# Transformer block with causal attention, pooling, spatial gating and final norm

A Trainium2 kernel in Tile, and a series of changes to it. Each change is traced through the code, then its result is given.

The kernel runs one block over 512 tokens of width 1024. The weights in `stream` arrive through `fetch` by DMA into three `raw` slots; `cut` has ScalarE copy a high part into `hi`, a pending entry in `lows` has VectorE subtract the low part into `lo`, and each chunk of a product with them is three matmuls into a PSUM bank. `attention()` is a generator over 32 pairs of head and query block: `scores`, `lowest`, `powers`, `normalise`, `turn` (transposes into the head's `ph` and `pl`) and `weigh`. `tick` advances it by 1.12 calls after each group of projection matmuls, along with the chains in `side`. The code enters `tc.manual_schedule()`, so each engine keeps the order in which the code issues its work, and semaphores and slot waits order the engines against each other.

## The inputs

The reference program's inputs, by name, type and shape:

~~~text
x: float32 [1, 512, 1024]
p: float32 [1, 1, 512, 256]
norm_g: float32 [1, 1024]
w_in: float32 [1, 1024, 3328]
w_out: float32 [1, 1024, 1024]
rel_bias: float32 [32, 8]
pool_w: float32 [1, 4, 64, 64]
pool_scale: float32 [1, 256]
sgu_w: float32 [1, 4, 128, 128]
sgu_b: float32 [1, 4, 128]
ple_w: float32 [1, 256, 1024]
ple_gate_w: float32 [1, 1024, 1024]
final_g: float32 [1024]
~~~

## The kernel

This version passes the check below.

~~~python
import math
from contextlib import ExitStack
import numpy as np
import concourse.bass as bass
import concourse.tile as tile
from concourse import mybir
from concourse.masks import make_identity
from concourse._compat import with_exitstack
F32 = mybir.dt.float32
F32R = mybir.dt.float32r
BF16 = mybir.dt.bfloat16
AF = mybir.ActivationFunctionType
ALU = mybir.AluOpType
P = 128
S = 512
D = 1024
NT = S // P
KD = D // P
HEADS = 8
HD = 64
DP = 256
EPS = 1e-6
BIG = 1e30
WINDOWS = (2, 4, 8, 16)
TW = 640
GATES = (4, 5, 6, 7, 0, 1, 2, 3)
UNIT = 4
WARM = 9
HELD = 6
RATE = 1.12
SS_AT = 2
POOL_WAIT = (4, 12)
def bucket_ranges():
    n = np.arange(0, S)
    nf = np.maximum(n, 1).astype(np.float32)
    large = 16 + (np.log(nf / np.float32(16)) / np.float32(math.log(8.0)) * np.float32(16)).astype(np.int32)
    b = np.where(n < 16, n, np.minimum(large, 31))
    out = []
    for v in range(32):
        at = np.nonzero(b == v)[0]
        out.append((int(at[0]), int(at[-1])))
    return out
@with_exitstack
def trunk(ctx: ExitStack, tc: tile.TileContext, t: dict, out: bass.AP):
    nc = tc.nc
    pool = lambda name, **k: ctx.enter_context(tc.tile_pool(name=name, **k))
    const = pool("const", bufs=1)
    wp = pool("wp", bufs=3)
    big = pool("big", bufs=1)
    gen = pool("gen", bufs=15)
    small = pool("small", bufs=4)
    dram = pool("dram", bufs=1, space=bass.MemoryType.DRAM)
    pm = pool("pm", bufs=3, space=bass.MemoryType.PSUM)
    pa = pool("pa", bufs=5, space=bass.MemoryType.PSUM)
    ctx.enter_context(tc.manual_schedule())
    def f(ap):
        return ap.bitcast(F32)
    def bank(p, name):
        return p.tile([P, 512], F32, tag="mm" if p is pm else "at", name=name)
    def temp(name, dt=F32):
        return gen.tile([P, 512], dt, tag="t", name=name)
    def cut_into(hi, lo, raw):
        nc.scalar.activation(hi, raw, AF.Copy)
        nc.vector.tensor_tensor(lo, raw, f(hi), op=ALU.subtract)
    def three(ps, lh, ll, rh, rl, first, last):
        return [lambda: nc.tensor.matmul(ps, lh, rh, start=first, stop=False),
                lambda: nc.tensor.matmul(ps, lh, rl, start=False, stop=False),
                lambda: nc.tensor.matmul(ps, ll, rh, start=False, stop=last)]
    def go(mms, n=UNIT):
        for i, m in enumerate(mms):
            m()
            if i % n == n - 1:
                yield
    def run(mms):
        for m in mms:
            m()
    stream = ([t["wv"][c] for c in range(4)] + [t[n][m] for m in range(2) for n in ("wq", "wk")]
              + [t["wxb"][0], t["wq"][2], t["wk"][2], t["wxb"][1], t["wvc"][0], t["wvc"][1], t["wq"][3], t["wk"][3], t["wu"][0], t["wu"][1]]
              + [t["wg"][c] for c in GATES] + [t["wo"][m] for m in range(KD)] + [t["wpg"][e, c] for e in range(2) for c in range(4)])
    raws, parts, used = [], [], [0]
    def fetch(upto):
        while len(raws) < min(upto, len(stream)):
            raw = wp.tile([P, 1024], F32, tag="raw", name=f"raw_{len(raws)}")
            nc.sync.dma_start(raw, stream[len(raws)])
            raws.append(raw)
    last_parts, lows = [], []
    def flush():
        for z in lows:
            z()
        lows.clear()
    def low(hi, lo, raw):
        return lambda: nc.vector.tensor_tensor(lo, raw, f(hi), op=ALU.subtract)
    def cut(upto):
        while len(parts) < min(upto, len(stream)):
            j = len(parts)
            fetch(j + 1)
            if j >= len(stream) - 2:
                if not last_parts:
                    last_parts.extend(big.tile([P, 2, 1024], F32R, tag=n, name=f"last_{n}") for n in ("ph", "pl"))
                hi, lo = (z[:, j - len(stream) + 2, :] for z in last_parts)
            else:
                hi, lo = (wp.tile([P, 1024], F32R, tag=n, name=f"{n}_{j}") for n in ("hi", "lo"))
            nc.scalar.activation(hi, raws[j], AF.Copy)
            lows.append(low(hi, lo, raws[j]))
            parts.append((hi, lo))
    def take(n=1):
        j = used[0]
        used[0] += n
        flush()
        cut(max(j + n, j + 3))
        if j == 0 or n > 1:
            flush()
        fetch(len(parts) + 3 - len(lows))
        return parts[j] if n == 1 else parts[j:j + n]
    zero = temp("zero")
    nc.vector.memset(zero, 0.0)
    pl_raw = [wp.tile([P, 1024], F32, tag="raw", name=f"raw_{n}") for n in ("pT", "plw0", "plw1")]
    for k in range(2):
        ks = slice(k * 512, (k + 1) * 512)
        nc.sync.dma_start(pl_raw[0][:, ks], t["pT"][:, ks])
        nc.sync.dma_start(pl_raw[1][:, ks], t["plw"][0][:, ks])
    nc.sync.dma_start(pl_raw[2], t["plw"][1])
    cols = const.tile([P, 10], F32, name="cols")
    nc.sync.dma_start(cols, t["cols"])
    relT = const.tile([HEADS, 32], F32, name="relT")
    nc.sync.dma_start(relT, t["relT"])
    xt = [big.tile([P, D], F32, tag="A", name=f"x_{j}", bufs=4) for j in range(4)]
    xk = [xt[k // 2][:, (k % 2) * 512:(k % 2 + 1) * 512] for k in range(KD)]
    for k in range(4):
        nc.sync.dma_start(xk[k], t["xT"][k])
    ident = const.tile([P, P], F32, name="ident")
    make_identity(nc, ident)
    flip = const.tile([P, P], F32, name="flip")
    nc.gpsimd.memset(flip, 0.0)
    nc.gpsimd.affine_select(flip, flip, pattern=[[1, P]], compare_op=ALU.not_equal, fill=1.0, base=-(P - 1), channel_multiplier=1)
    half = const.tile([P, 4], F32, name="half")
    nc.vector.memset(half, -0.5)
    ones = const.tile([P, 1], F32, name="ones")
    nc.vector.memset(ones, 1.0)
    warm = bank(pm, "ps_warm")
    zb = zero.bitcast(BF16)
    for _ in range(WARM):
        nc.tensor.matmul(warm, zb[:, :P], zb[:, :512], start=True, stop=True)
    tab = big.tile([HEADS, TW], F32, tag="ph", name="tab")
    nc.gpsimd.memset(tab, BIG)
    neg = const.tile([HEADS, 32], F32, name="neg")
    nc.gpsimd.tensor_scalar(neg, relT, -1.0, None, op0=ALU.mult)
    for b, (lo_d, hi_d) in enumerate(bucket_ranges()):
        n = hi_d - lo_d + 1
        a = 511 - hi_d
        nc.gpsimd.tensor_copy(tab[:, a:a + n], neg[:, b:b + 1].to_broadcast([HEADS, n]))
    tab_d = dram.tile([HEADS, TW], F32, name="tab_d")
    hth = big.tile([P, KD, S], F32R, tag="acth", name="hn_hi")
    htl = big.tile([P, KD, S], F32R, tag="actl", name="hn_lo")
    def gain(k):
        nc.scalar.activation(hth[:, k, :], xk[k], AF.Copy, scale=cols[:, k:k + 1])
        nc.vector.scalar_tensor_tensor(htl[:, k, :], xk[k], cols[:, k:k + 1], f(hth[:, k, :]), op0=ALU.mult, op1=ALU.subtract)
    pth, ptl = (wp.tile([P, 1024], F32R, tag=n, name=f"{n}_pT") for n in ("hi", "lo"))
    wh0, wl0 = (wp.tile([P, 1024], F32R, tag=n, name=f"{n}_plw0") for n in ("hi", "lo"))
    wh1, wl1 = (wp.tile([P, 1024], F32R, tag=n, name=f"{n}_plw1") for n in ("hi", "lo"))
    ple = [big.tile([P, D], F32, tag="ple", name=f"ple_{i}", bufs=4) for i in range(NT)]
    def ple_mm(ps, i, k, wh, wl):
        c = slice(k * 512 + i * P, k * 512 + (i + 1) * P)
        ks = slice(k * 512, (k + 1) * 512)
        run(three(ps, pth[:, c], ptl[:, c], wh[:, ks], wl[:, ks], k == 0, k == 1))
    ps0 = [bank(pa, f"ps_ple0{i}") for i in range(NT)]
    for k in range(2):
        ks = slice(k * 512, (k + 1) * 512)
        cut_into(pth[:, ks], ptl[:, ks], pl_raw[0][:, ks])
        cut_into(wh0[:, ks], wl0[:, ks], pl_raw[1][:, ks])
        for i in range(NT):
            ple_mm(ps0[i], i, k, wh0, wl0)
    fetch(1)
    for k in (4, 5):
        nc.sync.dma_start(xk[k], t["xT"][k])
    fetch(2)
    for k in (6, 7):
        nc.sync.dma_start(xk[k], t["xT"][k])
    cut_into(wh1, wl1, pl_raw[2])
    fetch(3)
    nc.sync.dma_start(tab_d, tab)
    gain(0)
    gain(1)
    for i in range(NT):
        nc.scalar.activation(ple[i][:, :512], ps0[i], AF.Copy)
        if i == 1:
            cut(1)
            flush()
    gain(2)
    gain(3)
    fetch(4)
    bias = []
    for h in range(HEADS):
        b_t = big.tile([P, 512], F32, tag="B", name=f"bias_{h}", bufs=8)
        nc.sync.dma_start(b_t, bass.AP(tensor=tab_d.tensor, offset=tab_d.offset + h * TW, ap=[[1, P], [1, 512]]))
        bias.append(b_t)
    for i in range(NT):
        ps = bank(pm, f"ps_ple1{i}")
        for k in range(2):
            ple_mm(ps, i, k, wh1, wl1)
        nc.scalar.activation(ple[i][:, 512:], ps, AF.Copy)
    for k in range(4, KD):
        gain(k)
    rstd = const.tile([P, NT], F32, name="rstd")
    rbc = temp("rbc")
    sqs = temp("sqs")
    sq_t = []
    def square(k):
        sq_t.append(temp(f"sq_{k}") if k else sqs)
        nc.scalar.activation(sq_t[k], xk[k], AF.Square)
        if k:
            nc.vector.tensor_tensor(sqs, sqs, sq_t[k], op=ALU.add)
    def row_scale():
        ps = bank(pm, "ps_ss")
        for i in range(NT):
            nc.tensor.matmul(ps[:, i:i + 1], sqs[:, i * P:(i + 1) * P], ones, start=True, stop=True)
        ms = const.tile([P, NT], F32, name="ms")
        nc.vector.tensor_scalar(ms, ps[:, :NT], 1.0 / D, EPS, op0=ALU.mult, op1=ALU.add)
        nc.gpsimd.tensor_tensor(rstd, ms, half, op=ALU.pow)
    def row_scale_wide():
        ps = bank(pm, "ps_rbc")
        for i in range(NT):
            nc.tensor.matmul(ps[:, i * P:(i + 1) * P], rstd[:, i:i + 1].to_broadcast([P, P]), ident, start=True, stop=True)
        nc.scalar.activation(rbc, ps, AF.Copy)
    def rescale(k):
        hn = temp(f"hn_{k}")
        nc.vector.scalar_tensor_tensor(hn, xk[k], cols[:, k:k + 1], rbc, op0=ALU.mult, op1=ALU.mult)
        nc.scalar.activation(hth[:, k, :], hn, AF.Copy)
        return low(hth[:, k, :], htl[:, k, :], hn)
    def value(i):
        v_t = big.tile([P, D], F32R, tag="A", name=f"v_{i}", bufs=4)
        v4 = v_t.rearrange("p (m b c) -> p m b c", b=4, c=HD)
        src = vps[i].rearrange("p (m e c) -> p m e c", e=2, c=HD)
        nc.scalar.activation(v4[:, :, 0::3, :], src, AF.Copy, scale=rstd[:, i:i + 1])
        for e in range(2):
            nc.vector.scalar_tensor_tensor(v4[:, :, 1 + e, :], src[:, :, e, :], rstd[:, i:i + 1], f(v4[:, :, 3 * e, :]),
                                           op0=ALU.mult, op1=ALU.subtract)
        vst.append(v_t)
    vst = []
    vps = [bank(pa, f"ps_v{i}") for i in range(NT)]
    for k in range(KD):
        if k % 2 == 0:
            wh, wl = take()
        if k < 2:
            for z in range(4 * k, 4 * k + 4):
                square(z)
        kk = k % 2
        for i in range(NT):
            run(three(vps[i], hth[:, k, i * P:(i + 1) * P], htl[:, k, i * P:(i + 1) * P],
                      wh[:, kk * 512:(kk + 1) * 512], wl[:, kk * 512:(kk + 1) * 512], k == 0, k == KD - 1))
        if k == SS_AT:
            row_scale()
        if k == SS_AT + 1:
            row_scale_wide()
        flush()
    for k in range(KD):
        lows.append(rescale(k))
        if k:
            lows.pop(0)()
    flush()
    sg_raw = temp("sg_raw")
    nc.sync.dma_start(sg_raw, t["sgT"])
    sgb = const.tile([P, 2, P], F32, name="sgb")
    for h in range(4):
        nc.sync.dma_start(sgb[(h % 2) * HD:(h % 2 + 1) * HD, h // 2, :],
                          bass.AP(tensor=t["sgb"].tensor, offset=t["sgb"].offset + h * P, ap=[[0, HD], [1, P]]))
    pw_raw = temp("pw_raw")[:, :256].rearrange("p (m q) -> p m q", m=2)
    nc.gpsimd.memset(pw_raw, 0.0)
    for g in range(4):
        r = slice((g % 2) * HD, (g % 2 + 1) * HD)
        nc.sync.dma_start(pw_raw[r, g // 2, r], t["pw"][g])
    inv = const.tile([P, 2], F32, name="inv")
    icnt = const.tile([P, 2, 16], F32, name="icnt")
    cnt = const.tile([P, 16], F32, name="cnt")
    nc.gpsimd.iota(cnt, pattern=[[1, 16]], base=1, channel_multiplier=0, allow_small_or_imprecise_dtypes=True)
    nc.gpsimd.affine_select(sg_raw.rearrange("p (h q) -> p h q", q=P), sg_raw.rearrange("p (h q) -> p h q", q=P),
                            pattern=[[0, 4], [1, P]], compare_op=ALU.is_ge, fill=0.0, base=0, channel_multiplier=-1)
    sgh = const.tile([P, 4 * P], F32R, name="sgh")
    sgl = const.tile([P, 4 * P], F32R, name="sgl")
    pwh = const.tile([P, 2, P], F32R, name="pwh")
    pwl = const.tile([P, 2, P], F32R, name="pwl")
    def prepare():
        cut_into(sgh, sgl, sg_raw)
        cut_into(pwh, pwl, pw_raw)
        for g, w in enumerate(WINDOWS):
            r = slice((g % 2) * HD, (g % 2 + 1) * HD)
            nc.vector.memset(inv[r, g // 2:g // 2 + 1], 1.0 / w)
            nc.vector.tensor_scalar(icnt[r, g // 2, :], cnt[r], float(w), None, op0=ALU.min)
        nc.vector.reciprocal(icnt, icnt)
    qk, probs, sums, score, heads, yat = {}, {}, {}, {}, {}, {}
    def project(name):
        wh, wl = take()
        ps = bank(pm, f"ps_{name}")
        mms = []
        for k in range(KD):
            w1, w2 = wh[:, k * P:(k + 1) * P], wl[:, k * P:(k + 1) * P]
            mms += three(ps, w1, w2, hth[:, k, :], htl[:, k, :], k == 0, k == KD - 1)
        return ps, mms
    side = []
    def make_q(m):
        ps, mms = project(f"q{m}")
        yield from go(mms)
        st = [gen.tile([P, 512], F32R, tag="q", name=f"qs_{2 * m + e}", bufs=4) for e in range(2)]
        b3 = lambda ap: ap.rearrange("p (i q) -> p i q", q=P)
        r = [slice(e * HD, (e + 1) * HD) for e in range(2)]
        def chain():
            sc = -1.0 / math.sqrt(HD)
            for e in range(2):
                nc.scalar.activation(b3(st[e][r[e]]), b3(ps[r[e]])[:, :, ::-1], AF.Copy, scale=sc)
            yield
            for e in range(2):
                nc.vector.scalar_tensor_tensor(b3(st[e][r[1 - e]]), b3(ps[r[e]])[:, :, ::-1], sc, f(b3(st[e][r[e]])),
                                               op0=ALU.mult, op1=ALU.subtract)
            qk[m] = [[z] for z in st]
        side.append(chain())
    def make_k(m):
        ps, mms = project(f"k{m}")
        yield from go(mms)
        r = [slice(e * HD, (e + 1) * HD) for e in range(2)]
        def chain():
            kl = gen.tile([P, 512], F32R, tag="kl", name=f"kl_{m}", bufs=2)
            kh = [gen.tile([P, 512], F32R, tag="kh", name=f"kh_{2 * m + e}", bufs=4) for e in range(2)]
            for e in range(2):
                nc.scalar.activation(kh[e][r[e]], ps[r[e]], AF.Copy)
            yield
            for e in range(2):
                nc.vector.tensor_tensor(kl[r[e]], ps[r[e]], f(kh[e][r[e]]), op=ALU.subtract)
                nc.scalar.activation(kh[e][r[1 - e]], ps[r[e]], AF.Copy)
            for e in range(2):
                qk[m][e] += [kh[e], kl]
        side.append(chain())
    lim = 0.5 * BIG * 256.0 / math.sqrt(HD)
    def scores(h, i):
        qs, kh, kl = qk[h // 2][h % 2]
        r = slice((h % 2) * HD, (h % 2 + 1) * HD)
        n = P * (i + 1)
        nn = max(n, 256)
        ps = bank(pa, f"ps_s{h}{i}")
        iq = slice(i * P, (i + 1) * P)
        nc.tensor.matmul(ps[:, :nn], qs[:, iq], kh[:, :nn], start=True, stop=False)
        nc.tensor.matmul(ps[:, :nn], qs[r, iq], kl[r, :nn], start=False, stop=True)
        sc = gen.tile([P, 512], F32, tag="p", name=f"s_{h}{i}", bufs=6)
        st = small.tile([P, 8], F32, tag="st", name=f"st_{h}{i}", bufs=8)
        probs[h, i], sums[h, i] = sc, st
        score[h, i] = ps
        if i >= 2:
            gs = gen.tile([P, 256], BF16, tag="gs", name=f"gs_{h}{i}", bufs=2)
            nc.scalar.activation(gs, ps[:, :256], AF.Copy, accum_out=st[:, 2:3])
    def lowest(h, i):
        n = P * (i + 1)
        sc, st, ps = probs[h, i], sums[h, i], score[h, i]
        b = bias[h][:, 512 - n:]
        if i < 2:
            nc.vector.tensor_tensor_reduce(sc[:, :n], ps[:, :n], b, 1.0, 3e38, ALU.add, ALU.min, st[:, 0:1])
        else:
            nc.vector.tensor_tensor_reduce(sc[:, :256], ps[:, :256], b[:, :256], 1.0, 3e38, ALU.add, ALU.min, st[:, 3:4])
            nc.vector.tensor_tensor_reduce(sc[:, 256:n], ps[:, 256:n], b[:, 256:], 1.0, 3e38, ALU.add, ALU.min, st[:, 4:5])
            nc.vector.tensor_scalar(st[:, 5:6], st[:, 2:3], lim, 1e38, op0=ALU.is_ge, op1=ALU.mult)
            nc.vector.scalar_tensor_tensor(st[:, 0:1], st[:, 3:4], st[:, 5:6], st[:, 4:5], op0=ALU.add, op1=ALU.min)
            nc.vector.tensor_tensor(st[:, 6:7], st[:, 0:1], st[:, 5:6], op=ALU.subtract)
    def powers(h, i):
        n = P * (i + 1)
        sc, st = probs[h, i], sums[h, i]
        if i < 2:
            nc.scalar.activation(sc[:, :n], sc[:, :n], AF.Exp, bias=st[:, 0:1], scale=-1.0, accum_out=st[:, 1:2])
        else:
            nc.scalar.activation(sc[:, :256], sc[:, :256], AF.Exp, bias=st[:, 6:7], scale=-1.0, accum_out=st[:, 1:2])
            nc.scalar.activation(sc[:, 256:n], sc[:, 256:n], AF.Exp, bias=st[:, 0:1], scale=-1.0, accum_out=st[:, 7:8])
    def normalise(h, i):
        n = P * (i + 1)
        sc, st = probs[h, i], sums[h, i]
        if i >= 2:
            nc.vector.tensor_tensor(st[:, 1:2], st[:, 1:2], st[:, 7:8], op=ALU.add)
        nc.vector.reciprocal(st[:, 2:3], st[:, 1:2])
        nc.vector.tensor_scalar(sc[:, :n], sc[:, :n], st[:, 2:3], None, op0=ALU.mult)
    def turn(h, i):
        if i == 0:
            heads[h] = [big.tile([P, NT, 512], F32R, tag=n, name=f"{n}_{h}") for n in ("ph", "pl")]
            for z in heads[h]:
                nc.gpsimd.memset(f(z[:, 3, 256:384]), 0.0)
        ph, pl = heads[h]
        n = i + 1
        ps = bank(pa, f"ps_t{h}{i}")
        for j in range(n):
            nc.tensor.transpose(ps[:, j * P:(j + 1) * P], probs[h, i][:, j * P:(j + 1) * P], flip)
        src = ps[:, :n * P].rearrange("p (j q) -> p j q", q=P)
        iq = slice(i * P, (i + 1) * P)
        nc.scalar.activation(ph[:, :n, iq], src, AF.Copy)
        return low(ph[:, :n, iq], pl[:, :n, iq], src)
    def weigh(h):
        ph, pl = heads[h]
        m, e = h // 2, h % 2
        if e == 0:
            yat[m] = temp(f"y_{m}")
        y = yat[m]
        ps = bank(pa, f"ps_o{h}")
        for j in range(NT):
            a = P * min(j, 2)
            lv = vst[j][:, h * P:(h + 1) * P]
            nc.tensor.matmul(ps[:, a:], lv, ph[:, j, a:], start=(j == 0), stop=False)
            nc.tensor.matmul(ps[:, a:], lv, pl[:, j, a:], start=False, stop=(j == NT - 1))
        r = slice(e * HD, (e + 1) * HD)
        o = slice((1 - e) * HD, (2 - e) * HD)
        nc.scalar.activation(y[r], ps[o], AF.Copy)
        return lambda: nc.vector.tensor_tensor(y[r], ps[r], y[r], op=ALU.add)
    def attention():
        tiles = [(h, i) for h in range(HEADS) for i in range(NT)]
        at = lambda d: tiles[d] if 0 <= d < len(tiles) else None
        add = None
        for s in range(len(tiles) + 4):
            part = turn(*at(s - 2)) if at(s - 2) else None
            if add:
                add()
                add = None
            yield
            if at(s - 3) and s % NT == 2:
                add = weigh(at(s - 3)[0])
            if at(s):
                scores(*at(s))
            if part:
                part()
            if at(s):
                lowest(*at(s))
            if at(s - 1):
                normalise(*at(s - 1))
            yield
            if at(s):
                powers(*at(s))
            yield
    vn = {}
    def make_vn():
        w = take(2)
        for i in range(NT):
            ps = bank(pm, f"ps_vc{i}")[:, :256]
            mms = []
            for k in range(KD):
                wh, wl = w[k // 4]
                c = slice((k % 4) * 256, (k % 4 + 1) * 256)
                mms += three(ps, hth[:, k, i * P:(i + 1) * P], htl[:, k, i * P:(i + 1) * P], wh[:, c], wl[:, c], k == 0, k == KD - 1)
            yield from go(mms, 2 * UNIT)
            def chain(i=i, ps=ps):
                bs = small.tile([P, 6], F32, tag="bs", name=f"bs_{i}")
                mv = small.tile([P, 4], F32, tag="mv", name=f"mv_{i}")
                nc.vector.bn_stats(bs, ps)
                nc.vector.bn_aggr(mv[:, :2], bs)
                nc.gpsimd.tensor_scalar(mv[:, 2:3], mv[:, 1:2], EPS, None, op0=ALU.add)
                nc.gpsimd.tensor_tensor(mv[:, 3:4], mv[:, 2:3], half[:, :1], op=ALU.pow)
                yield
                yield
                v = temp(f"vn_{i}")[:, :256]
                nc.vector.tensor_scalar(v, ps, mv[:, 0:1], mv[:, 3:4], op0=ALU.subtract, op1=ALU.mult)
                vs = temp(f"vns_{i}", F32R)
                nc.scalar.activation(vs[:, :256], v, AF.Copy)
                yield
                low(vs[:, :256], vs[:, 256:], v)()
                vn[i] = (vs[:, :256], vs[:, 256:])
            side.append(chain())
    def mix(m):
        y = temp(f"y_{6 + m}")
        for half_ in range(2):
            ps = bank(pm, f"ps_sg{m}{half_}")
            for a in range(2):
                vh, vl = vn[2 * half_ + a]
                c = slice(m * P, (m + 1) * P)
                w = slice(m * 256, (m + 1) * 256)
                run(three(ps[:, a * 256:(a + 1) * 256], vh[:, c], vl[:, c], sgh[:, w], sgl[:, w], True, True))
            p4 = ps.rearrange("p (a e q) -> p a e q", a=2, e=2)
            for e in range(2):
                r = slice(e * HD, (e + 1) * HD)
                nc.vector.tensor_tensor(
                    y[r, half_ * 256:(half_ + 1) * 256].rearrange("p (a q) -> p a q", a=2), p4[r, :, e, :],
                    sgb[r, m:m + 1, :].to_broadcast([HD, 2, P]), op=ALU.add)
        yat[6 + m] = y
    def make_u(m):
        ps, mms = project(f"u{m}")
        yield from go(mms)
        mix(m)
        nc.vector.tensor_tensor(yat[6 + m], ps, yat[6 + m], op=ALU.mult)
    def pooling(m):
        ps, mms = project(f"xb{m}")
        yield from go(mms)
        def chain():
            a = temp(f"pool_x{m}")
            nc.scalar.activation(a, ps, AF.Copy)
            two = [temp(f"pool_s{m}{z}") for z in range(2)]
            w_lo, w_hi = WINDOWS[2 * m], WINDOWS[2 * m + 1]
            step, src, dst = 1, a, 0
            while 2 * step <= w_hi:
                r = slice(0, P) if 2 * step <= w_lo else slice(HD, P)
                d = two[dst]
                nc.gpsimd.tensor_tensor(d[r, step:], src[r, step:], src[r, :512 - step], op=ALU.add)
                nc.gpsimd.tensor_copy(d[r, :step], src[r, :step])
                if 2 * step > w_lo:
                    nc.gpsimd.tensor_copy(d[:HD], src[:HD])
                src, dst, step = d, 1 - dst, 2 * step
            for _ in range(POOL_WAIT[m]):
                yield
            pf = two[dst]
            nc.vector.scalar_tensor_tensor(pf[:, 16:], src[:, 16:], inv[:, m:m + 1], a[:, 16:], op0=ALU.mult, op1=ALU.subtract)
            nc.vector.tensor_tensor(pf[:, :16], src[:, :16], icnt[:, m, :], op=ALU.mult)
            nc.vector.tensor_tensor(pf[:, :16], pf[:, :16], a[:, :16], op=ALU.subtract)
            yield
            ph, pl = temp(f"pooled_h{m}", F32R), temp(f"pooled_l{m}", F32R)
            nc.scalar.activation(ph, pf, AF.Copy)
            yield
            low(ph, pl, pf)()
            yield
            ps2 = bank(pm, f"ps_pool{m}")
            run(three(ps2, pwh[:, m, :], pwl[:, m, :], ph, pl, True, True))
            y = temp(f"y_{4 + m}")
            nc.scalar.activation(y, ps2, AF.Copy, scale=cols[:, 8 + m:9 + m])
            yat[4 + m] = y
        side.append(chain())
    yh, yl = {}, {}
    y4, held, busy, credit = [], [], [], [0]
    def gate(c):
        ps, mms = project(f"g{c}")
        yield from go(mms)
        def chain():
            sg = temp(f"sg_{c}")
            if len(yh) + len(held) < HELD:
                held.append(c)
                nc.scalar.activation(sg, ps, AF.Copy)
                while busy:
                    yield
                for _ in range(GATES.index(c)):
                    yield
                nc.scalar.activation(sg, sg, AF.Silu)
            else:
                nc.scalar.activation(sg, ps, AF.Silu)
            yield
            nc.vector.tensor_tensor(sg, sg, yat[c], op=ALU.mult)
            if c >= 4:
                hi, lo = (big.tile([P, 512], F32R, tag="B", name=f"y{n}_{c}", bufs=8) for n in "hl")
            else:
                if not y4:
                    y4.extend(big.tile([P, NT, 512], F32R, tag=n, name=f"y4{n}") for n in ("ph", "pl"))
                hi, lo = y4[0][:, c, :], y4[1][:, c, :]
            nc.scalar.activation(hi, sg, AF.Copy)
            yield
            low(hi, lo, sg)()
            yh[c], yl[c] = hi, lo
        side.append(chain())
    def tick():
        flush()
        for g in list(side):
            try:
                next(g)
            except StopIteration:
                side.remove(g)
        credit[0] += RATE
        while busy and credit[0] >= 1:
            credit[0] -= 1
            try:
                next(busy[0])
            except StopIteration:
                busy.clear()
    def through(g):
        for _ in g:
            tick()
    through(make_q(0))
    prepare()
    for i in range(NT):
        value(i)
    through(make_k(0))
    while side:
        tick()
    credit[0] = 0
    busy.append(attention())
    through(make_q(1))
    through(make_k(1))
    through(pooling(0))
    through(make_q(2))
    through(make_k(2))
    through(pooling(1))
    through(make_vn())
    through(make_q(3))
    through(make_k(3))
    through(make_u(0))
    through(make_u(1))
    for c in GATES:
        through(gate(c))
    ht = []
    for j in range(4):
        h_t = big.tile([P, D], F32, tag="A", name=f"h_{j}", bufs=4)
        for z in range(2):
            nc.sync.dma_start(h_t[:, z * 512:(z + 1) * 512], t["xT"][2 * j + z])
            ht.append(h_t[:, z * 512:(z + 1) * 512])
    h2h = big.tile([P, KD, S], F32R, tag="acth", name="h_hi")
    h2l = big.tile([P, KD, S], F32R, tag="actl", name="h_lo")
    def part(m, ps, w, span):
        for c in span:
            cs = slice(c * P, (c + 1) * P)
            run(three(ps, w[0][:, cs], w[1][:, cs], yh[c], yl[c], c == GATES[0], c == GATES[-1]))
    def residual(m, ps):
        nc.vector.tensor_tensor(ht[m], ps, ht[m], op=ALU.add)
        cut_into(h2h[:, m, :], h2l[:, m, :], ht[m])
    w = take(2)
    ps = [bank(pm, f"ps_h{m}") for m in range(2)]
    for m in range(2):
        part(m, ps[m], w[m], GATES[:-1])
        while side:
            tick()
    for m in range(2):
        part(m, ps[m], w[m], GATES[-1:])
        residual(m, ps[m])
    for m in range(2, KD):
        w = take()
        ps = bank(pm, f"ps_h{m}")
        part(m, ps, w, GATES)
        flush()
        residual(m, ps)
    h2 = {(i, e): big.tile([P, 512], F32, tag="B", name=f"h2_{i}{e}", bufs=8) for e in range(2) for i in range(NT)}
    sq = const.tile([P, 4 * NT], F32, name="sq")
    def rows(i, e):
        tp = bank(pm, f"ps_hr{i}{e}")
        for k in range(4):
            nc.tensor.transpose(tp[:, k * P:(k + 1) * P], ht[4 * e + k][:, i * P:(i + 1) * P], ident)
        nc.scalar.activation(h2[i, e], tp, AF.Copy)
    def gated(i, c0, n, ps, dst, acc):
        g = temp(f"gate_{i}{c0}")[:, :n]
        nc.scalar.activation(g, ps, AF.Sigmoid)
        yield
        nc.vector.tensor_tensor(g, g, ple[i][:, c0:c0 + n], op=ALU.mult)
        nc.vector.tensor_tensor(dst, g, dst, op=ALU.add)
        yield
        junk = gen.tile([P, 512], BF16, tag="junk", name=f"fsq_{i}{c0}", bufs=2)
        nc.scalar.activation(junk[:, :n], dst, AF.Square, accum_out=acc)
    def norm(i, n):
        v1 = small.tile([P, 2], F32, tag="fv", name=f"fv_{i}")
        nc.vector.scalar_tensor_tensor(v1[:, 0:1], sq[:, 4 * i:4 * i + 1], D * EPS, sq[:, 4 * i + n:4 * i + n + 1], op0=ALU.add, op1=ALU.add)
        nc.gpsimd.tensor_tensor(v1[:, 1:2], v1[:, 0:1], half[:, :1], op=ALU.pow)
        return v1[:, 1:2]
    ps = [bank(pa, f"ps_g0{i}") for i in range(NT)]
    for c in range(4):
        wh, wl = take()
        for k in (2 * c, 2 * c + 1):
            z = slice((k % 2) * 512, (k % 2 + 1) * 512)
            for i in range(NT):
                run(three(ps[i], h2h[:, k, i * P:(i + 1) * P], h2l[:, k, i * P:(i + 1) * P], wh[:, z], wl[:, z], k == 0, k == KD - 1))
        flush()
        for n in (2 * c, 2 * c + 1):
            rows(n % NT, n // NT)
    fg = wp.tile([P, D], F32, tag="raw", name="fg")
    nc.sync.dma_start(fg, bass.AP(tensor=t["fg"].tensor, offset=t["fg"].offset, ap=[[0, P], [1, D]]))
    nc.gpsimd.tensor_scalar(fg, fg, math.sqrt(D), None, op0=ALU.mult)
    w = take(4)
    for i in range(NT):
        side.append(gated(i, 0, 512, ps[i], h2[i, 0], sq[:, 4 * i:4 * i + 1]))
    def second(i, a, b, n):
        ps = bank(pa, f"ps_g1{i}{n}")[:, :b - a]
        mms = []
        for k in range(KD):
            wh, wl = w[k // 2]
            z = slice((k % 2) * 512 + a, (k % 2) * 512 + b)
            mms += three(ps, h2h[:, k, i * P:(i + 1) * P], h2l[:, k, i * P:(i + 1) * P], wh[:, z], wl[:, z], k == 0, k == KD - 1)
        yield from go(mms)
        def chain():
            yield from gated(i, 512 + a, b - a, ps, h2[i, 1][:, a:b], sq[:, 4 * i + 1 + n:4 * i + 2 + n])
            if i == NT - 1:
                if n == 0:
                    nc.vector.tensor_tensor(h2[i, 1][:, a:b], h2[i, 1][:, a:b], fg[:, 512 + a:512 + b], op=ALU.mult)
                    nc.vector.tensor_tensor(sq[:, 4 * i:4 * i + 1], sq[:, 4 * i:4 * i + 1], sq[:, 4 * i + 1:4 * i + 2], op=ALU.add)
                return
            r = norm(i, 1)
            yield
            for e in range(2):
                es = slice(e * 512, (e + 1) * 512)
                nc.vector.scalar_tensor_tensor(h2[i, e], h2[i, e], r, fg[:, es], op0=ALU.mult, op1=ALU.mult)
                nc.sync.dma_start(out[i * P:(i + 1) * P, es], h2[i, e])
        side.append(chain())
    for i in range(NT - 1):
        through(second(i, 0, 512, 0))
    i = NT - 1
    nc.gpsimd.tensor_tensor(h2[i, 0], h2[i, 0], fg[:, :512], op=ALU.mult)
    through(second(i, 0, 256, 0))
    through(second(i, 256, 512, 1))
    while side:
        tick()
    r = norm(i, 2)
    rs = slice(i * P, (i + 1) * P)
    nc.scalar.activation(h2[i, 0], h2[i, 0], AF.Copy, scale=r)
    nc.vector.scalar_tensor_tensor(h2[i, 1][:, 256:], h2[i, 1][:, 256:], r, fg[:, 768:], op0=ALU.mult, op1=ALU.mult)
    nc.vector.tensor_scalar(h2[i, 1][:, :256], h2[i, 1][:, :256], r, None, op0=ALU.mult)
    nc.sync.dma_start(out[rs, 512:], h2[i, 1])
    nc.scalar.dma_start(out[rs, :512], h2[i, 0])
def _layout(i):
    a = {k: np.asarray(v) for k, v in i.items()}
    def rows(w, c0, c1, kk):
        k = w.shape[0] // P
        v = w[:, c0:c1].reshape(k // kk, kk, P, c1 - c0)
        return v.transpose(0, 2, 1, 3).reshape(k // kk, P, kk * (c1 - c0))
    w = a["w_in"][0]
    col = lambda c: rows(w, c, c + P, KD)[0]
    o = {
        "xT": a["x"][0].T.reshape(KD, P, S),
        "pT": a["p"][0, 0].T.reshape(2, P, S).transpose(1, 0, 2).reshape(P, 2 * S),
        "plw": np.stack([rows(a["ple_w"][0], e * 512, (e + 1) * 512, 2)[0] for e in range(2)]),
        "wq": np.stack([col(m * P) for m in range(4)]),
        "wk": np.stack([col(512 + m * P) for m in range(4)]),
        "wv": rows(w, 1024, 1536, 2),
        "wg": np.stack([col(c) for c in (1536, 1664, 1792, 1920, 2304, 2432, 3072, 3200)]),
        "wxb": np.stack([col(2048 + m * P) for m in range(2)]),
        "wu": np.stack([col(2560 + m * P) for m in range(2)]),
        "wvc": rows(w, 2816, 3072, 4),
        "wo": np.stack([rows(a["w_out"][0], m * P, (m + 1) * P, KD)[0] for m in range(KD)]),
        "wpg": np.stack([rows(a["ple_gate_w"][0], e * 512, (e + 1) * 512, 2) for e in range(2)]),
        "relT": a["rel_bias"].T,
        "cols": np.concatenate([a["norm_g"][0].reshape(KD, P).T, a["pool_scale"][0].reshape(2, P).T], axis=1),
        "sgT": a["sgu_w"][0].transpose(2, 0, 1).reshape(P, 4 * P),
        "sgb": a["sgu_b"][0],
        "pw": a["pool_w"][0],
        "fg": a["final_g"],
    }
    return {k: np.ascontiguousarray(v) for k, v in o.items()}
def kernel(**inputs):
    import concourse.bacc as _bacc
    from concourse.bass_utils import run_bass_kernel_spmd as _run
    nc = _bacc.Bacc("TRN2", target_bir_lowering=False, num_devices=1)
    arrays, args = {}, {}
    for name, a in _layout(inputs).items():
        arrays[f"in_{name}"] = a
        args[name] = nc.dram_tensor(f"in_{name}", a.shape, mybir.dt.from_np(a.dtype), kind="ExternalInput").ap()
    out = nc.dram_tensor("out_h", (S, D), F32, kind="ExternalOutput").ap()
    with tile.TileContext(nc) as tc:
        trunk(tc, args, out)
    r = _run(nc, [arrays], core_ids=[0])
    return np.asarray(r.results[0]["out_h"]).reshape(1, S, D)
~~~

## The check

Each version is built for the chip and then run in the instruction-level simulator with its race detector on. The run must end, and the outputs must be finite and agree with the reference within bounds. A version can fail by a data race (a PSUM bank conflict among them), a semaphore race, a deadlock, NaN or inf, wrong values, a read of memory that it has not written, or a refusal by the build. The simulator fills memory that was never written with NaN and refuses most reads of bytes that still belong to an earlier tile. Tile gives a tile its slot at its first write; tiles of one tag take their slots in the order in which the code first writes them, while other ready work may be reordered; a deadlock over slots is found when the kernel is built.

## Change 1, to the kernel above

~~~diff
--- before.py
+++ after.py
@@ -26,9 +26,10 @@
 GATES = (4, 5, 6, 7, 0, 1, 2, 3)
 UNIT = 4
 WARM = 9
+LAG = 3
 HELD = 6
 RATE = 1.12
-SS_AT = 2
+SS_AT = 3
 POOL_WAIT = (4, 12)
 def bucket_ranges():
     n = np.arange(0, S)
@@ -103,12 +104,12 @@
             nc.scalar.activation(hi, raws[j], AF.Copy)
             lows.append(low(hi, lo, raws[j]))
             parts.append((hi, lo))
-    def take(n=1):
+    def take(n=1, ahead=3):
         j = used[0]
         used[0] += n
         flush()
-        cut(max(j + n, j + 3))
-        if j == 0 or n > 1:
+        cut(max(j + n, j + ahead))
+        if n > 1:
             flush()
         fetch(len(parts) + 3 - len(lows))
         return parts[j] if n == 1 else parts[j:j + n]
@@ -240,7 +241,7 @@
     vps = [bank(pa, f"ps_v{i}") for i in range(NT)]
     for k in range(KD):
         if k % 2 == 0:
-            wh, wl = take()
+            wh, wl = take(ahead=2 if k < 6 else 3)
         if k < 2:
             for z in range(4 * k, 4 * k + 4):
                 square(z)
@@ -321,12 +322,11 @@
             kl = gen.tile([P, 512], F32R, tag="kl", name=f"kl_{m}", bufs=2)
             kh = [gen.tile([P, 512], F32R, tag="kh", name=f"kh_{2 * m + e}", bufs=4) for e in range(2)]
             for e in range(2):
-                nc.scalar.activation(kh[e][r[e]], ps[r[e]], AF.Copy)
+                for z in range(2):
+                    nc.scalar.activation(kh[e][r[z]], ps[r[e]], AF.Copy)
             yield
             for e in range(2):
                 nc.vector.tensor_tensor(kl[r[e]], ps[r[e]], f(kh[e][r[e]]), op=ALU.subtract)
-                nc.scalar.activation(kh[e][r[1 - e]], ps[r[e]], AF.Copy)
-            for e in range(2):
                 qk[m][e] += [kh[e], kl]
         side.append(chain())
     lim = 0.5 * BIG * 256.0 / math.sqrt(HD)
@@ -407,22 +407,22 @@
         tiles = [(h, i) for h in range(HEADS) for i in range(NT)]
         at = lambda d: tiles[d] if 0 <= d < len(tiles) else None
         add = None
-        for s in range(len(tiles) + 4):
-            part = turn(*at(s - 2)) if at(s - 2) else None
+        for s in range(len(tiles) + LAG + 2):
+            part = turn(*at(s - LAG)) if at(s - LAG) else None
             if add:
                 add()
                 add = None
             yield
-            if at(s - 3) and s % NT == 2:
-                add = weigh(at(s - 3)[0])
+            if at(s - LAG - 1) and (s - LAG) % NT == 0:
+                add = weigh(at(s - LAG - 1)[0])
             if at(s):
                 scores(*at(s))
+            if at(s - 1):
+                normalise(*at(s - 1))
             if part:
                 part()
             if at(s):
                 lowest(*at(s))
-            if at(s - 1):
-                normalise(*at(s - 1))
             yield
             if at(s):
                 powers(*at(s))
~~~

The change turns attention's transposes three steps after the scores and moves `normalise` ahead of `part()`, copies both halves of each `kh` before the yield, cuts the first weights later through `ahead`, and delays `row_scale` one iteration. Two things are to be checked: whether `weigh(h)` can always run so that `turn(h + 1, 0)` gets the single `ph`/`pl` slot, and whether every `lo` is written before its matmuls.

With `LAG = 3`, `turn(h + 1, 0)` is issued at step 4h + 7, and `(s - LAG) % NT == 0` puts `weigh(h)` in the same step, one `yield` later. `turn(h, 3)` and its `part()` belong to step 4h + 6, so head h's `ph` and `pl` are complete. The new head's memsets and copy wait for the slot on GpSimd and ScalarE. On TensorE only its transposes and at most one group of projection matmuls, with weights cut at an earlier `take`, precede `weigh(h)`. Counting ticks from `busy.append(attention())`, the chains' matmuls into `ps2` fall in ticks 26 and 52, in the latter before `turn(4, 0)`, and those of `mix` come after ticks 66 and 72, so none stands between a `turn(h + 1, 0)` and its `weigh(h)`. Of five `pa` banks only the transposes' bank is pending, so `weigh(h)` runs and frees the slot. `weigh(7)` is at step 35; step 36 calls its `add`.

`lo` of weight 0 is emitted by `cut(1)` and `flush()` before the loop. The takes at k = 0, 2, 4 cut weights 1, 2, 3, and the `flush()` ending each iteration emits their `lo` before the next take. At k = 6 weights 4 and 5 follow likewise. `kl` and both halves of `kh` are written before `qk` receives them, and `row_scale` at k = 3 follows all eight squares.

Verdict: it passes the check.

Result: the version passed the check.

## Change 2, to the kernel above

~~~diff
--- before.py
+++ after.py
@@ -103,12 +103,12 @@
             nc.scalar.activation(hi, raws[j], AF.Copy)
             lows.append(low(hi, lo, raws[j]))
             parts.append((hi, lo))
-    def take(n=1):
+    def take(n=1, ahead=3):
         j = used[0]
         used[0] += n
         flush()
-        cut(max(j + n, j + 3))
-        if j == 0 or n > 1:
+        cut(max(j + n, j + ahead))
+        if n > 1:
             flush()
         fetch(len(parts) + 3 - len(lows))
         return parts[j] if n == 1 else parts[j:j + n]
@@ -240,10 +240,11 @@
     vps = [bank(pa, f"ps_v{i}") for i in range(NT)]
     for k in range(KD):
         if k % 2 == 0:
-            wh, wl = take()
+            wh, wl = take(ahead=2 if k < 6 else 3)
         if k < 2:
             for z in range(4 * k, 4 * k + 4):
                 square(z)
+            flush()
         kk = k % 2
         for i in range(NT):
             run(three(vps[i], hth[:, k, i * P:(i + 1) * P], htl[:, k, i * P:(i + 1) * P],
~~~

The change gives `take` an `ahead` argument, cuts two weights ahead instead of three in the value loop until `k` is 6, drops the flush for `j == 0`, and flushes after the squares. Two things are to be checked: whether each `lo` is written before the matmuls on `vps` read it, and whether each `raw` slot that `fetch` refills has had its pending subtraction in `lows` emitted.

`cut(1)` followed by `flush()` in the `ple` copies writes `lo` of weight 0 before the value loop, so the dropped `j == 0` flush guarded nothing that k = 0 and 1 read. At k = 0 the take cuts weight 1, and the flush after the squares emits its `lo`; it is read at k = 2 and 3. At k = 2 and 4 the takes cut weights 2 and 3. Those iterations have no squares, but the `flush()` ending the iteration emits each `lo`, before its matmuls at k = 4 and 6. At k = 6 `ahead` is 3, and weights 4 and 5 are cut for `make_q(0)` and `make_k(0)`.

`fetch(len(parts) + 3 - len(lows))` counts only weights whose subtraction is emitted, plus three slots. At k = 0 that is 2 + 3 - 1 = 4, already fetched. At k = 2 it is 5: the fifth `raw` takes the slot of weight 1, subtracted at k = 0. At k = 4 it is 6, after weight 2. At k = 6 it is 6 + 3 - 2 = 7, after weight 3. No refill waits for a subtraction still in `lows`.

Verdict: it passes the check.

Result: the version passed the check.

## Change 3, on top of change 1

~~~diff
--- before.py
+++ after.py
@@ -245,6 +245,7 @@
         if k < 2:
             for z in range(4 * k, 4 * k + 4):
                 square(z)
+            flush()
         kk = k % 2
         for i in range(NT):
             run(three(vps[i], hth[:, k, i * P:(i + 1) * P], htl[:, k, i * P:(i + 1) * P],
~~~

The change adds a `flush()` after the squares in the first two iterations of the value loop, so pending low parts are emitted before that iteration's matmuls. Two things are to be checked: whether the `lo` slot taken by the flushed subtraction is released by work emitted earlier, and whether the subtraction's `raw` and `hi` still hold the same weight when it runs.

When the new `flush()` runs at k = 0, `lows` holds one entry, the subtraction of weight 1 that the take with `ahead=2` left pending. At k = 1 there is no take and the list is empty. The tag `lo` has three slots, first used by `pT`, `plw0` and `plw1`. Weight 0 could take the slot of `plw0`, whose readers are the `ps0` matmuls. The slots of `pT` and `plw1` were last read by `ple_mm(ps, i, k, wh1, wl1)`, issued before the loop. So weight 1's `lo` waits only for work emitted earlier, and none of it depends on the value matmuls that follow.

The entry binds `raws[1]` and the `hi` that `cut` had just made. The next fetch that needs weight 1's `raw` slot is the fifth, issued by the take at k = 2, where 3 + 3 - 1 = 5; the subtraction is emitted two iterations before it. Its `hi` slot cannot go to another weight before the matmuls at k = 2 and 3, which read that `hi`. Both operands therefore still belong to weight 1, and its `lo` is emitted before the matmuls at k = 2, which wait for it.

Verdict: it passes the check.

Result: the version passed the check.

## Change 4, on top of change 3

~~~diff
--- before.py
+++ after.py
@@ -414,16 +414,16 @@
                 add()
                 add = None
             yield
-            if at(s - LAG - 1) and (s - LAG) % NT == 0:
-                add = weigh(at(s - LAG - 1)[0])
+            if at(s - 3) and s % NT == 2:
+                add = weigh(at(s - 3)[0])
             if at(s):
                 scores(*at(s))
-            if at(s - 1):
-                normalise(*at(s - 1))
             if part:
                 part()
             if at(s):
                 lowest(*at(s))
+            if at(s - 1):
+                normalise(*at(s - 1))
             yield
             if at(s):
                 powers(*at(s))
~~~

The change puts `weigh` back at `s % NT == 2` on `at(s - 3)` and `normalise` back after `lowest`, while `turn` stays at `s - LAG`. Two things are to be checked: whether `probs` is normalised before `turn` transposes it, and whether all of `ph` and `pl` of head `h`, including what `part()` writes, is written before `weigh(h)` reads it.

`normalise(*at(s - 1))` treats tile d in step d + 1, and `turn(*at(s - LAG))` transposes tile d at the start of step d + 3. Moving `normalise` behind `lowest` shifts it only inside its own step, so `probs` is normalised well before its transposes. The `p` tag has six slots for the tiles alive across those steps. This place holds.

`at(s - 3)` with `s % NT == 2` puts `weigh(h)` at step 4h + 6. `turn(h, 3)` has `s - LAG` = 4h + 3, which is step 4h + 6 as well. Within that step `turn` issues the copy into `ph[:, :4, 384:512]` first, then after the `yield` comes `weigh`, then `scores`, and only then `if part:` with `part()`, the sole writer of `pl[:, :4, 384:512]`.

For head 0, at step 6, `weigh(0)` has j = 0 and a = 0, so its second matmul reads `pl[:, 0, 0:]`, all 512 columns. Columns 384 to 511 have no writer yet, and this is the first head in the tag `pl`. The read meets unwritten memory; a chip would use whatever lies there.

Verdict: it reads memory that it has not written, or goes out of bounds.

Result: the version read memory that it had not written, or went out of bounds.

~~~text
RuntimeError: Attempt to read data for sbuf tensor pl_0_714 (id: 122) accessed memory that's partially uninitialized
~~~

## Change 5, to the kernel above

~~~diff
--- before.py
+++ after.py
@@ -74,8 +74,8 @@
     def run(mms):
         for m in mms:
             m()
-    stream = ([t["wv"][c] for c in range(4)] + [t[n][m] for m in range(2) for n in ("wq", "wk")]
-              + [t["wxb"][0], t["wq"][2], t["wk"][2], t["wxb"][1], t["wvc"][0], t["wvc"][1], t["wq"][3], t["wk"][3], t["wu"][0], t["wu"][1]]
+    stream = ([t["wv"][c] for c in range(4)] + [t[n][m] for m in range(3) for n in ("wq", "wk")]
+              + [t["wxb"][0], t["wq"][3], t["wk"][3], t["wxb"][1], t["wvc"][0], t["wvc"][1], t["wu"][0], t["wu"][1]]
               + [t["wg"][c] for c in GATES] + [t["wo"][m] for m in range(KD)] + [t["wpg"][e, c] for e in range(2) for c in range(4)])
     raws, parts, used = [], [], [0]
     def fetch(upto):
~~~

The change reorders `stream` so that the third `wq`/`wk` pair comes before `wxb[0]` and the fourth before `wxb[1]`, leaving the calls below as they are. Two things are to be checked: whether `stream` still has the length by which `cut` picks the entries for `last_parts`, and whether each `take()` in `make_q`, `make_k`, `pooling` and `make_vn` receives the weight that function multiplies by.

The first bracket of `stream` grows from four `wv` and four projection weights to four and six, and the second shrinks from ten entries to eight: 18 before and 18 after. With 8 `wg`, 8 `wo` and 8 `wpg` entries the length stays 42, so `j >= len(stream) - 2` still picks entries 40 and 41 for `last_parts`. This place holds.

`take()` hands out entries by position alone: `j = used[0]`. The calls run `make_q` and `make_k` for 0 and 1 (entries 4 to 7), then `pooling(0)`, `make_q(2)`, `make_k(2)`, `pooling(1)`, `make_vn()`, `make_q(3)`, `make_k(3)`. Entries 8 to 15 are now `wq[2]`, `wk[2]`, `wxb[0]`, `wq[3]`, `wk[3]`, `wxb[1]`, `wvc[0]`, `wvc[1]`.

So `pooling(0)` multiplies by `wq[2]`, `make_q(2)` by `wk[2]`, `make_k(2)` by `wxb[0]` and `pooling(1)` by `wq[3]`. `make_vn` gets `wk[3]` and `wxb[1]`, while `make_q(3)` and `make_k(3)` get the two `wvc` entries. Every entry is 128 by 1024, so no shape or slot objects. Heads 4 to 7, both pooling branches and the spatial gate are computed from the wrong weights.

Verdict: it gives wrong values.

Result: the version gave wrong values.

~~~text
output 0 (1, 512, 1024): relative error 3.979e-01 (under 2e-2 is asked for); farthest at (0, 104, 571): -2.545814037322998 for -0.04024573788046837
~~~
